# A change to a kernel

A Trainium2 kernel in raw Bass. Each change is traced through the code before it is run; then its result is given, and at the end why.

## The inputs

From the reference program:

~~~python
D_MODEL = 1024
BATCH = 1
SEQ = 512
DEPTH = 2
HEAD_DIM = 64
N_HEADS_A = 6
DILATED_PATTERNS = ((128, 1), (512, 4), (2048, 16))
N_HEADS_B = 6
Q_LORA_RANK = 384
KV_LORA_RANK = 256
QK_NOPE_DIM = 64
QK_ROPE_DIM = 32
V_HEAD_DIM = 64
ROPE_BASE = 10000.0
MLA_Q_BLOCK = 128
N_HEADS_C = 4
GRID_W = 64
NA_ROWS = 8
NA_COLS = 16
NA_COL_BLOCK = 16
NA_COL_SPAN = 32
WIDTH_A = N_HEADS_A * HEAD_DIM
WIDTH_B = N_HEADS_B * V_HEAD_DIM
WIDTH_C = N_HEADS_C * HEAD_DIM
MIX_WIDTH = WIDTH_A + WIDTH_B + WIDTH_C
SPLIT_SIZES = (WIDTH_A, WIDTH_A, WIDTH_A, Q_LORA_RANK, KV_LORA_RANK, QK_ROPE_DIM, WIDTH_C, WIDTH_C, WIDTH_C)
IN_COLS = sum(SPLIT_SIZES)
D_FF = 2816
N_EXPERTS = 8
TOP_K = 2
D_FF_EXPERT = 3584
MOE_BLOCK = 128
RMS_EPS = 1e-6
NEG_INF = -1e30
kernel_name = "hybrid_dilated_mla_neighbourhood_moe_encoder"
_drawn_inputs = setup_inputs
def setup_inputs(seed: int = 0) -> dict:
    key = jax.random.key(seed)
    ks = jax.random.split(key, 24)
    f32 = jnp.float32
    n_dense = (DEPTH + 1) // 2
    n_moe = DEPTH // 2
    res = (2 * DEPTH) ** -0.5
    def normal(k, shape, fan_in, gain=1.0):
        return jax.random.normal(k, shape, f32) * (gain * fan_in ** -0.5)
    def norm_gain(k, shape):
        return 1.0 + 0.02 * jax.random.normal(k, shape, f32)
    return {
        "x": jax.random.normal(ks[0], (BATCH, SEQ, D_MODEL), f32),
        "g_mix": norm_gain(ks[1], (DEPTH, D_MODEL)),
        "w_in": normal(ks[2], (DEPTH, D_MODEL, IN_COLS), D_MODEL),
        "g_q": norm_gain(ks[3], (DEPTH, Q_LORA_RANK)),
        "g_kv": norm_gain(ks[4], (DEPTH, KV_LORA_RANK)),
        "w_uq": normal(ks[5], (DEPTH, Q_LORA_RANK, N_HEADS_B * (QK_NOPE_DIM + QK_ROPE_DIM)), Q_LORA_RANK),
        "w_ukv": normal(ks[6], (DEPTH, KV_LORA_RANK, N_HEADS_B * (QK_NOPE_DIM + V_HEAD_DIM)), KV_LORA_RANK),
        "rpb": 0.1 * jax.random.normal(ks[7], (DEPTH, N_HEADS_C, 2 * NA_ROWS - 1, 2 * NA_COLS - 1), f32),
        "g_out_a": norm_gain(ks[8], (DEPTH, WIDTH_A)),
        "g_out_b": norm_gain(ks[9], (DEPTH, WIDTH_B)),
        "g_out_c": norm_gain(ks[10], (DEPTH, WIDTH_C)),
        "w_o": normal(ks[11], (DEPTH, MIX_WIDTH, D_MODEL), MIX_WIDTH, res),
        "g_ffn": norm_gain(ks[12], (DEPTH, D_MODEL)),
        "w1": normal(ks[13], (n_dense, D_MODEL, D_FF), D_MODEL),
        "w3": normal(ks[14], (n_dense, D_MODEL, D_FF), D_MODEL),
        "w2": normal(ks[15], (n_dense, D_FF, D_MODEL), D_FF, res),
        "w_router": normal(ks[16], (n_moe, D_MODEL, N_EXPERTS), D_MODEL),
        "e_w1": normal(ks[17], (n_moe, N_EXPERTS, D_MODEL, D_FF_EXPERT), D_MODEL),
        "e_w3": normal(ks[18], (n_moe, N_EXPERTS, D_MODEL, D_FF_EXPERT), D_MODEL),
        "e_w2": normal(ks[19], (n_moe, N_EXPERTS, D_FF_EXPERT, D_MODEL), D_FF_EXPERT, res),
        "g_final": norm_gain(ks[20], (D_MODEL,)),
    }
def setup_inputs(seed=0):
    import zlib
    import numpy as np
    out = dict(_drawn_inputs(seed))
    spreads = {}
    factors = {'g_q': 5.59,
     'g_kv': 3.313,
     'g_out_a': 4.992,
     'g_out_b': 4.04,
     'g_out_c': 5.026,
     'g_ffn': 3.173,
     'g_final': 2.965}
    for name, (base, spread) in spreads.items():
        noise = np.random.default_rng([zlib.crc32(name.encode()), seed]).standard_normal(out[name].shape)
        drawn = base * np.exp(spread * noise) if base else spread * noise
        out[name] = __import__('jax').numpy.asarray(drawn.astype(out[name].dtype))
    for name, factor in factors.items():
        out[name] = (out[name] * factor).astype(out[name].dtype)
    return out
~~~

## The kernel

This version passes the check below. Parts that the changes do not touch are left out, as marked.

~~~python
from contextlib import ExitStack
import concourse.bass as bass
from concourse import mybir
F32 = mybir.dt.float32
F32R = mybir.dt.float32r
U32 = mybir.dt.uint32
I32 = mybir.dt.int32
ALU = mybir.AluOpType
ACT = mybir.ActivationFunctionType
AX = mybir.AxisListType
P = 128
SEQ, D, LAYERS = 512, 1024, 2
NT = SEQ // P
ND = D // P
HD = 64
HA, HB, HC = 6, 6, 4
NH = HA + HB + HC
RQ, RKV, ROPE = 384, 256, 32
QKB = HD + ROPE
WA, WB, WC = HA * HD, HB * HD, HC * HD
IN_COLS = 3 * WA + RQ + RKV + ROPE + 3 * WC
COL_QA, COL_KA, COL_VA = 0, WA, 2 * WA
COL_B = 3 * WA
COL_QC = COL_B + RQ + RKV + ROPE
COL_KC, COL_VC = COL_QC + WC, COL_QC + 2 * WC
DB = RQ + RKV + ROPE
DFF = 2816
NE, DFE = 8, 3584
GRID, NAR, NAC = 64, 8, 16
EPS = 1e-6
NEG = -1e30
STRIP = 2 * SEQ - P
UNIT = 2 * P
NU = (2 * SEQ) // UNIT + NE - 1
PADW = 128
RING = 6144
T_ID = 0
T_EPS = T_ID + P
T_COS = T_EPS + 1
T_SIN = T_COS + NT * HB * 16
T_DIST = T_SIN + NT * HB * 16
T_AMASK = T_DIST + STRIP
T_CMASK = T_AMASK + STRIP
T_TRI = T_CMASK + GRID
T_ONES = T_TRI + P
T_UNIT = T_ONES + P
T_E = T_UNIT + NU * NE
T_W = T_E + NE
PAIRS = [("A", 0), ("A", 1), ("A", 2), ("B", 0), ("B", 1), ("B", 2), ("C", 0), ("C", 1)]
STEPS = NH * NT
FT = DFF // P
FE = DFE // P
ARENA = 25472
ROWS = 2 * D
FC = 4
CHUNKS = FE // FC
SLOTS = 7
SLOT = ND * FC * P
PARTS = 3 * CHUNKS
EHS = 4
GIVEN_GU, GIVEN_FREE, GIVEN_Y, GIVEN_TURN = FE, 4, 4, 2
Y_TURNS = {2: (0, 1), 4: (2, 3)}
CLASSES = [128, 132, 136, 140, 144, 148, 152, 156, 160, 168, 176, 184, 192, 208, 224, 256]
HIGH = -(1 << 12)
WS = 3
VS = 3
GROUPS = [(0, WA), (WA, WA + WB), (WA + WB, D)]
CH = DFF // UNIT
SLOPES = [2.0 ** (-8.0 * (h + 1) / HA) for h in range(HA)]
QSCALE = {"A": HD ** -0.5, "B": QKB ** -0.5, "C": HD ** -0.5}
ROT = 6
# ... lines 72 to 93 left out
def second_norm_jobs(l):
    j = []
    for t in range(NT + 2):
        j += [(("op", t, 1), "D")] if t < NT else []
        j += [(("h2", t - 1, i), "AD"[i]) for i in range(2)] if 1 <= t <= NT else []
        j += [(("lg", t - 2), "D")] if t >= 2 and l == LAYERS - 1 else []
    return j
def prep_jobs(p):
    if PAIRS[p][0] == "B":
        return [(("qk", p, w, i), "AD"[w]) for i in range(2) for w in range(2)]
    return [(("qk", p, w), "AD"[w]) for w in range(2)]
def prep_at(p, k):
    js = prep_jobs(p)
    at = [1, 2, 3, 4] if len(js) == 4 else [1, 3]
    return [js[at.index(k)]] if k in at else []
def dense_jobs():
    j = [((m, f), "AD"[m == "u"]) for f in range(FT) for m in ("g", "u")]
    j += [(("d", i, t), "D") for i in range(2) for t in range(NT)]
    return j
def moe_front_jobs():
    return [(("lt",), "D"), (("rk",), "D")]
def split_order():
    order = [("w", 0), ("w", 1), ("x", 0), ("w", 2), ("x", 1), ("x", 2), ("x", 3)]
    order += [("w", j) for j in range(WS, 2 * FT)] + [("h", 0), ("v", 0), ("v", 1)]
    for f in range(1, FT):
        order += [("h", f), ("v", f + 1)]
    return order + [("v", n) for n in range(FT + 1, 2 * FT)]
SPLITS = split_order()
def split_of(kind, j):
    return SPLITS.index((kind, j))
class Jobs:
    def __init__(self):
        self.at, self.who, self.nth, self.count = {}, [], [], {"A": 0, "D": 0, "X": 0}
# ... lines 127 to 137 left out
    def bank(self, *name):
        return self.at[name] % ROT
    def filled(self, *name):
        return self.at[name] + 1
    def emptied(self, *name):
        return self.nth[self.at[name]]
def trunk(nc, a):
    J = Jobs()
    ctx = ExitStack()
    with ctx:
        def sb(name, cols, dt=F32, rows=P):
            return ctx.enter_context(nc.sbuf_tensor(name, [rows, cols], dt))
        def sem(name):
            return ctx.enter_context(nc.semaphore(name))
        ps = ctx.enter_context(nc.psum_tensor("ps", [P, 8, 512], F32))
# ... lines 153 to 155 left out
        ring = sb("weight_ring", 2 * RING)
        gains = sb("gains", 3 * D + RQ + RKV)
        tab = sb("tables", T_W)
        small = sb("small", 256)
        A0_at = nc.sbuf_base
        A0 = sb("attention_arena", ARENA)
        off = [0]
        def part(n):
            s = off[0]
            off[0] += n
            assert off[0] <= ARENA, off[0]
            return A0[:, s:s + n]
# ... lines 168 to 182 left out
        on = lat[:, 0:NT * D].rearrange("p (t d) -> p t d", t=NT)
# ... lines 184 to 212 left out
        at = (FT + 22) * SEQ
# ... lines 214 to 216 left out
        rms = small[:, 12:24]
        rr = small[:, 24:36]
        mx = small[:, 36:40]
        nmx = small[:, 40:44]
        ls = small[:, 44:52].rearrange("p (b t) -> p b t", b=2)
        rl = small[:, 52:60].rearrange("p (b t) -> p b t", b=2)
        slot_at = [ring[:, SLOT * i:SLOT * (i + 1)] for i in range(3)] \
            + [A0[:, 4 * D + SLOT * i:4 * D + SLOT * (i + 1)] for i in range(SLOTS - 3)]
        gate_up = [v.rearrange("p (k c) -> p k c", k=ND) for v in slot_at]
        down = [v.rearrange("p (f c) -> p f c", f=FC) for v in slot_at]
        rows = A0[:, 0:ROWS].rearrange("p (b d) -> p b d", b=2)
        yrow = A0[:, ROWS:2 * ROWS].rearrange("p (b d) -> p b d", b=2)
        at = 4 * D + (SLOTS - 3) * SLOT
        yT = A0[:, at:at + ND * UNIT].rearrange("p (k s) -> p k s", k=ND)
        at += ND * UNIT
        eh = A0[:, at:at + EHS * UNIT].rearrange("p (f s) -> p f s", f=EHS)
        at += EHS * UNIT
        esil = A0[:, at:at + 2 * UNIT].rearrange("p (b s) -> p b s", b=2)
        at += 2 * UNIT
        logitT = A0[0:NE, at:at + SEQ]
        assert at + SEQ <= ARENA
        h4 = on
        XT = hT[:, 0:ND * UNIT].rearrange("p (k s) -> p k s", k=ND)
        back = A0[:, 0:8 * D].rearrange("p (n d) -> p n d", n=2 * NT)
        used = [0]
        def rt(*shape):
            n = 1
            for d in shape:
                n *= d
            v = gains[:, 2 * D + used[0]:2 * D + used[0] + n]
            used[0] += n
            return v.rearrange("p (a b) -> p a b", a=shape[0]) if len(shape) == 2 else v
        logit, top, lot0, lot1, both = (rt(NT, NE) for _ in range(5))
        pick = rt(NT * NE).bitcast(U32).rearrange("p (t e) -> p t e", t=NT)
        rank, hit = rt(NT, NE), rt(NT, NE)
        pickf, slotf = rt(NT, 2), rt(NT, 2)
        gap, eg, den, g0, g1 = (rt(NT) for _ in range(5))
        tile_cnt = rt(NT, NE)
        cnt, more, units, incl, excl, first, tot = (rt(NE) for _ in range(7))
        past, owns, left = rt(NU, NE), rt(NU, NE), rt(NU, NE)
        planf = rt(3 * NU + 2)
        plan = rt(3 * NU + 2).bitcast(I32)
        slot = rt(NT * 2).bitcast(U32)
        wr = rt(ND * NE).rearrange("p (k e) -> p k e", k=ND)
        rows_dram = nc.dram_tensor("rows_by_slot", [(NU + 2) * UNIT, D], F32).ap()
        y_dram = nc.dram_tensor("results_by_slot", [(NU + 1) * UNIT, D], F32).ap()
        pad_dram = nc.dram_tensor("padded_bias", [GRID, LAYERS * HC * 15, PADW], F32).ap()
        loaded = [sem("ring_loaded_0"), sem("ring_loaded_1")]
# ... lines 265 to 267 left out
        act_link = sem("act_order")
        rpb_in, pad_set, pad_out = sem("position_bias_loaded"), sem("pad_set"), sem("pad_stored")
        filled = sem("banks_filled")
        emptied = {"A": sem("banks_emptied_by_act"), "D": sem("banks_emptied_by_dve"), "X": sem("exponentials_done")}
# ... lines 272 to 276 left out
        pv_done = sem("head_steps_accumulated")
# ... lines 278 to 285 left out
        filled_before, router_in = sem("rows_filled_before_scatter"), sem("router_loaded")
        gates_sub, gates_exp, lots_ready = sem("gate_gap_ready"), sem("gate_exp_done"), sem("lots_ready")
        slots_ready, plan_ready, scattered = sem("slots_ready"), sem("plan_ready"), sem("rows_scattered")
        rows_in, slot_in = sem("unit_rows_loaded"), [sem(f"slot_loaded_{i}") for i in range(SLOTS)]
        turned, turn_out = sem("unit_turns_filled"), sem("unit_turns_emptied")
        gu_filled, e_silu, gu_free = sem("gate_up_filled"), sem("expert_silu_done"), sem("gate_up_banks_given")
        dn_done, y_out, y_stored = sem("down_steps_done"), sem("unit_results_emptied"), sem("results_stored")
        w2_used = sem("slices_of_w2_used")
        gathered = [sem(f"results_gathered_{t}") for t in range(NT)]
        final_gain, idle_set = sem("final_gain_loaded"), sem("idle_rows_set")
        entries = []
        def wsrc(ap, c0, n):
            return ap[:, c0:c0 + n].rearrange("(k p) c -> p k c", p=P)
        def entry(key, loads, last):
            entries.append((key, loads, last))
        for l in range(LAYERS):
# ... lines 302 to 322 left out
        n_of = {e[0]: n for n, e in enumerate(entries)}
# ... lines 324 to 328 left out
        def wview(key, i=0):
            n = n_of[key]
            o, k, c, _ = entries[n][1][i]
            s = (n % 2) * RING + o
            return ring[:, s:s + k * c].rearrange("p (k c) -> p k c", k=k)
        def layer_gains(l):
            return [(g_mix, a["g_mix"][l]), (g_ffn, a["g_ffn"][l]),
                    (g_out[:, 0:WA], a["g_out_a"][l]), (g_out[:, WA:WA + WB], a["g_out_b"][l]),
                    (g_out[:, WA + WB:], a["g_out_c"][l]), (g_q, a["g_q"][l]), (g_kv, a["g_kv"][l])]
        NG = 7
        block = ctx.enter_context(nc.Block())
        def parts_free(engine, kind, j):
            if kind == "w" and j >= WS:
                engine.wait_ge(filled, J.filled(0, "gu"[(j - WS) % 2], (j - WS) // 2))
            elif kind == "v" and j < VS:
                engine.wait_ge(filled, J.filled(0, "u", FT - 2 if j < 2 else FT - 1))
            elif kind == "v" and j - VS == FT - 1:
                engine.wait_ge(filled, J.filled(0, "d", 0, NT - 1))
            elif kind == "v":
                engine.wait_ge(w2_used, j - VS + 1 - (j - VS >= FT))
        @block.sync
        def _(sp):
            sp.dma_start(x3[:, 0, :], a["x"][0, 0:P, :]).then_inc(x_in[0], 16)
            sp.dma_start(tab[:, 0:T_COS], a["tables"][:, 0:T_COS]).then_inc(ident_in, 16)
            sp.dma_start(g_mix, a["g_mix"][0].partition_broadcast(P)).then_inc(mix_in, 16)
            sp.dma_start(x3[:, 1, :], a["x"][0, P:2 * P, :]).then_inc(x_in[1], 16)
            for n, (key, loads, last) in enumerate(entries):
                if n >= 2:
                    last_use = entries[n - 2][2]
                    if last_use[0] == "split":
                        sp.wait_ge(low_made, split_of(*last_use[1:]) + 1)
                    else:
                        sp.wait_ge(filled, J.filled(*last_use))
                for (o, k, c, src) in loads:
                    s = (n % 2) * RING + o
                    sp.dma_start(ring[:, s:s + k * c].rearrange("p (k c) -> p k c", k=k), src)\
                        .then_inc(loaded[n % 2], 16)
                if n == 0:
                    for t in range(2, NT):
                        sp.dma_start(x3[:, t, :], a["x"][0, t * P:(t + 1) * P, :]).then_inc(x_in[t], 16)
                    sp.dma_start(tab[:, T_COS:], a["tables"][:, T_COS:]).then_inc(tab_in, 16)
            sp.wait_ge(router_in, 16)
            L = LAYERS - 1
            sp.wait_ge(filled, J.filled(L, "h2", NT - 1, 1))
            def load_part(e, p):
                c, m = divmod(p, 3)
                if m < 2:
                    src = a[("e_w1", "e_w3")[m]][0][e][:, c * FC * P:(c + 1) * FC * P].rearrange("(k p) c -> p k c", p=P)
                    sp.dma_start(gate_up[p % SLOTS], src).then_inc(slot_in[p % SLOTS], 16)
                else:
                    src = a["e_w2"][0][e][c * FC * P:(c + 1) * FC * P, :].rearrange("(f p) c -> p f c", p=P)
                    sp.dma_start(down[p % SLOTS], src).then_inc(slot_in[p % SLOTS], 16)
            def slot_used(u, p):
                c, m = divmod(p, 3)
                sp.wait_ge(dn_done if m == 2 else gu_filled, u * FE + (c * FC + FC + GIVEN_GU))
            for p in range(SLOTS):
                load_part(0, p)
            sp.wait_ge(plan_ready, 1)
            n_units = sp.value_load(plan[0:1, 2 * NU:2 * NU + 1], min_val=1, max_val=NU)
            with sp.Fori(0, NU) as u:
                with sp.If(u < n_units):
                    e = sp.value_load(plan[0:1, bass.ds(u, 1)], min_val=0, max_val=NE - 1)
                    nxt = sp.value_load(plan[0:1, bass.ds(u + 2 * NU + 1, 1)], min_val=0, max_val=NE - 1)
                    for p in range(SLOTS, PARTS):
# ... lines 393 to 399 left out
                with sp.Else():
                    sp.dma_start(y_dram[bass.ds(u * UNIT + UNIT, UNIT), :], a["x"][0][0:UNIT, :]).then_inc(idle_set, 16)
            for t in range(NT):
                sp.wait_ge(fin_ready, t + 1)
                sp.dma_start(a["out"][0][t * P:(t + 1) * P, :], x3[:, t, :]).then_inc(out_done, 16)
            sp.wait_ge(out_done, 16 * NT)
        @block.gpsimd
        def _(pool):
# ... lines 408 to 416 left out
            pool.dma_start(pad_dram.rearrange("c r w -> r c w"),
                           padt.unsqueeze(1).to_broadcast([LAYERS * HC * 15, GRID, PADW])).then_inc(pad_out, 16)
            pool.wait_ge(pad_out, 16)
            halves = 0
            for l in range(LAYERS):
                for n in range(HA + HC):
                    if l and n == 0:
                        pool.wait_ge(filled, J.filled(0, "d", 1, NT - 1))
                    if l or n >= 2:
                        m = l * (HA + HC) + n - 2
# ... lines 427 to 437 left out
                    else:
# ... lines 439 to 447 left out
                        cm = tab[:, T_CMASK:T_CMASK + GRID].unsqueeze(1).to_broadcast([P, 14, GRID])
                        nc.gpsimd.tensor_tensor(b3, b3, cm, ALU.add).then_inc(strip_ready, 1)
                if l == 0:
                    for i in range((NU + 1) * UNIT // SEQ):
                        pool.dma_start(rows_dram[UNIT + i * SEQ:UNIT + (i + 1) * SEQ, :], a["x"][0]).then_inc(filled_before, 16)
                    pool.wait_ge(gains_free, 1)
                    for dst, src in layer_gains(1):
                        pool.dma_start(dst, src.partition_broadcast(P)).then_inc(gains_in, 16)
            pool.wait_ge(y_ready, LAYERS * NT)
            pool.dma_start(wr, a["w_router"][0].rearrange("(k p) e -> p k e", p=P)).then_inc(router_in, 16)
            pool.dma_start(g_mix, a["g_final"].partition_broadcast(P)).then_inc(final_gain, 16)
            pool.wait_ge(filled_before, 16 * ((NU + 1) * UNIT // SEQ))
            pool.wait_ge(h_ready, 2 * LAYERS * NT)
            pool.wait_ge(slots_ready, 1)
            for t in range(NT):
                for j in range(2):
                    pool.indirect_dma_start(rows_dram, bass.IndirectOffsetOnAxis(ap=slot[:, 2 * t + j:2 * t + j + 1], axis=0),
                                            h4[:, t, :], None).then_inc(scattered, 16)
            pool.wait_ge(plan_ready, 1)
            n_units = pool.value_load(plan[0:1, 2 * NU:2 * NU + 1], min_val=1, max_val=NU)
            pool.wait_ge(scattered, 16 * 2 * NT)
            pool.dma_start(rows, rows_dram[UNIT:2 * UNIT, :].rearrange("(b p) d -> p b d", p=P)).then_inc(rows_in, 16)
            with pool.Fori(0, NU) as u:
                with pool.If(u < n_units):
                    pool.wait_ge(turned, u * 8 + 4)
                    pool.dma_start(rows, rows_dram[bass.ds(u * UNIT + 2 * UNIT, UNIT), :]
                                   .rearrange("(b p) d -> p b d", p=P)).then_inc(rows_in, 16)
            pool.wait_ge(y_stored, n_units * 16 + 32)
            pool.sem_inc(idle_set, 16)
# ... lines 477 to 485 left out
        def _(pe):
            pe.wait_ge(ident_in, 16)
            def take(*name):
                n = J.at[name]
                if n >= ROT:
                    pe.wait_ge(emptied[J.who[n - ROT]], J.nth[n - ROT])
                return ps[:, n % ROT, :]
            def arrived(key):
                n = n_of[key]
                pe.wait_ge(loaded[n % 2], full_at[n])
            def emptied_upto(*name):
                pe.wait_ge(emptied[J.who[J.at[name]]], J.emptied(*name))
            def turn(job, srcs):
                b = take(*job)
                for i, s in enumerate(srcs):
                    w = s.shape[1]
                    last = nc.tensor.transpose(b[0:w, i * P:(i + 1) * P], s, ident)
                last.then_inc(filled, 1)
            def rows_times(job, lhsT, w, kt, t, c0, n):
                b = take(*job)
                for k in range(kt):
                    last = nc.tensor.matmul(b[:, 0:n], lhsT[:, k, t * P:(t + 1) * P], w[:, k, c0:c0 + n],
                                            start=(k == 0), stop=(k == kt - 1))
                last.then_inc(filled, 1)
            def cols_times(job, w, c0):
                b = take(*job)
                for k in range(ND):
                    last = nc.tensor.matmul(b[:, :], w[:, k, c0:c0 + P], hT3[:, k, :],
                                            start=(k == 0), stop=(k == ND - 1))
                last.then_inc(filled, 1)
            def parts_made(n):
                pe.wait_ge(low_made, n + 1)
                pe.wait_ge(high_made, n + 1)
            def norm_turn(l, name, t):
                rows = h4 if name == "h2" else mixed
                pe.wait_ge(h_ready, (2 * l + (name == "h2")) * NT + t + 1)
                for i in range(2):
                    turn((l, name, t, i), [rows[:, t, (4 * i + k) * P:(4 * i + k + 1) * P] for k in range(4)])
            def turned_rows_stored(l, name, t):
                emptied_upto(l, name, t, 0)
                emptied_upto(l, name, t, 1)
            def prep(l, name):
                p, w = name[1], name[2]
                kind, pp = PAIRS[p]
                if kind == "B":
                    h = 2 * pp + name[3]
                    src = kvn4 if w else qn4
                    turn((l,) + name, [src[:, t, h, 0:QKB] for t in range(NT)])
                    return
                key = (l, "qk" + kind)
                arrived(key)
                cols_times((l,) + name, wview(key), (WA if kind == "A" else WC) * w + P * pp)
            def logits(t):
                turned_rows_stored(LAYERS - 1, "h2", t)
                b = take(LAYERS - 1, "lg", t)
                for k in range(ND):
                    last = nc.tensor.matmul(b[0:NE, 0:P], wr[:, k, :], hT3[:, k, t * P:(t + 1) * P],
                                            start=(k == 0), stop=(k == ND - 1))
                last.then_inc(filled, 1)
            for l in range(LAYERS):
# ... lines 546 to 574 left out
                def scores(g):
                    h, t = divmod(g, NT)
                    p, i = divmod(h, 2)
                    kind = PAIRS[p][0]
                    rows = QKB if kind == "B" else HD
                    if t == 0:
                        for name, _ in prep_jobs(p):
                            emptied_upto(l, *name)
                    b = take(l, "S", g)
                    nc.tensor.matmul(b[:, :], qk5[0:rows, p % 2, 0, i, t * P:(t + 1) * P],
                                     qk5[0:rows, p % 2, 1, i, :], start=True, stop=True).then_inc(filled, 1)
# ... lines 586 to 638 left out
                if l == 0:
                    for j in range(2 * FT):
                        b = take(l, "gu"[j % 2], j // 2)
                        parts_made(max(split_of("w", j), split_of("x", NT - 1)))
                        for k in range(ND):
                            for w, xx in ((1, xh3), (0, xl3), (0, xh3)):
                                last = nc.tensor.matmul(b, w5[:, j % WS, w, k, :], xx[:, k, :],
                                                        start=(k == 0 and w == 1), stop=(k == ND - 1 and xx is xh3 and w == 0))
                        last.then_inc(filled, 1)
                    for i in range(2):
                        banks = []
                        def product(f, t):
                            v = v_parts[(i * FT + f) % VS]
                            parts = ((hl3[f], 0), (hh3[:, f, :], 1), (hh3[:, f, :], 0))
                            for n, (h, j) in enumerate(parts):
                                last = nc.tensor.matmul(banks[t], h[:, t * P:(t + 1) * P], v[:, j, :],
                                                        start=(f == 0 and n == 0), stop=(f == FT - 1 and n == 2))
                            return last
                        behind = VS if i else 0
                        for f in range(FT - behind):
                            parts_made(max(split_of("v", i * FT + f), split_of("h", f)))
                            for t in range(NT):
# ... lines 661 to 663 left out
                                if f == FT - 1:
                                    last.then_inc(filled, 1)
                                elif t == NT - 1:
                                    last.then_inc(w2_used, 1)
                        if behind:
                            parts_made(len(SPLITS) - 1)
                            for t in range(NT):
                                for f in range(FT - behind, FT):
                                    last = product(f, t)
                                last.then_inc(filled, 1)
            pe.sem_inc(gu_filled, GIVEN_GU)
            pe.sem_inc(dn_done, GIVEN_GU)
# ... lines 676 to 678 left out
            for t in range(NT):
                last = nc.tensor.transpose(b[:, t * NE:(t + 1) * NE], logitT[:, t * P:(t + 1) * P], ident[0:NE, 0:NE])
            last.then_inc(filled, 1)
            pe.wait_ge(lots_ready, 1)
            b = take(l, "rk")
            every = both.rearrange("p t e -> p (t e)")
            nc.tensor.matmul(b[:, 0:NT * NE], tri, every, start=True, stop=True)
            nc.tensor.matmul(b[:, P:P + NT * NE], ones, every, start=True, stop=True).then_inc(filled, 1)
            pe.wait_ge(plan_ready, 1)
            pe.wait_ge(emptied["D"], J.emptied(l, "rk"))
            n_units = pe.value_load(plan[0:1, 2 * NU:2 * NU + 1], min_val=1, max_val=NU)
            def rows_turned(i):
                for k in range(2):
                    for r in range(2):
                        last = nc.tensor.transpose(ps[:, 6 + i % 2, (2 * k + r) * P:(2 * k + r + 1) * P],
                                                   rows[:, r, (2 * i + k) * P:(2 * i + k + 1) * P], ident)
                last.then_inc(turned, 1)
            def next_rows_turned(u, i):
                pe.wait_ge(rows_in, u * 16 + 32)
                pe.wait_ge(turn_out, u * 8 + (4 + i + 3 + GIVEN_TURN))
                rows_turned(i)
            def results_turned(u, i):
                pe.wait_ge(y_out, u * 4 + GIVEN_Y)
                pe.wait_ge(turn_out, u * 8 + (i + 3 + GIVEN_TURN))
                for r in range(2):
                    for k in range(2):
                        last = nc.tensor.transpose(ps[:, 6 + i % 2, (2 * r + k) * P:(2 * r + k + 1) * P],
                                                   yT[:, 2 * i + k, r * P:(r + 1) * P], ident)
                last.then_inc(turned, 1)
            def part_in(u, p):
                pe.wait_ge(slot_in[p % SLOTS], (u * (PARTS // SLOTS) + (p // SLOTS + 1)) * 16)
            def gate_up_step(u, f, n):
                c, i = divmod(f, FC)
                pe.wait_ge(gu_free, u * FE + (f - 1 + GIVEN_FREE))
                for m in range(2):
                    if i == 0:
                        part_in(u, 3 * c + m)
                    w = gate_up[(3 * c + m) % SLOTS]
                    for k in range(ND):
                        last = nc.tensor.matmul(ps[:, f % 2, m * UNIT:m * UNIT + n], w[:, k, i * P:(i + 1) * P],
                                                XT[:, k, 0:n], start=(k == 0), stop=(k == ND - 1))
                last.then_inc(gu_filled, 1)
            def down_step(u, f, n):
                c, i = divmod(f, FC)
                if i == 0:
                    part_in(u, 3 * c + 2)
                if f == 0:
                    pe.wait_ge(y_out, u * 4 + GIVEN_Y)
                pe.wait_ge(gu_free, u * FE + (f + 1 + GIVEN_FREE))
                w = down[(3 * c + 2) % SLOTS]
                for d in range(ND):
                    at = (d % 2) * UNIT
                    last = nc.tensor.matmul(ps[:, 2 + d // 2, at:at + n], w[:, i, d * P:(d + 1) * P], eh[:, f % EHS, 0:n],
                                            start=(f == 0 and d % 2 == 0), stop=(f == FE - 1), skip_group_check=True)
                last.then_inc(dn_done, 1)
            def unit_body(u, n):
                pe.wait_ge(turn_out, u * 8 + (4 + GIVEN_TURN))
                for f in range(FE):
                    if f == FE - 1:
# ... lines 738 to 744 left out
                    if f:
                        down_step(u, f - 1, n)
                next_rows_turned(u, 2)
                next_rows_turned(u, 3)
                down_step(u, FE - 1, n)
                return back
            pe.wait_ge(rows_in, 16)
            for i in range(4):
                pe.wait_ge(turn_out, i - 1 + GIVEN_TURN)
                rows_turned(i)
            at_unit = pe.alloc_register("unit")
            only_pe = [mybir.EngineType.PE]
            def body_of(n):
                return f"unit_of_up_to_{n}"
            pe.reg_mov(at_unit, 0)
            pe.addr_align(256, offset=0, max_nops=0)
# ... lines 761 to 784 left out
        def _(act):
            def bank(*name):
                act.wait_ge(filled, J.filled(*name))
                return ps[:, J.bank(*name), :]
            def copy_out(dst, job, n=512):
                nc.scalar.copy(dst, bank(*job)[:, 0:n]).then_inc(emptied["A"], 1)
            roots = [0, 0]
            def root(n):
                roots[0] += 1
                act.wait_ge(sq_done, roots[0])
                nc.scalar.activation(rms[:, 0:n], ssq[:, 0:n], ACT.Sqrt).then_inc(rms_ready, 1)
            links = [0]
            def square(src, col, scratch=hr[:, 1, :]):
                n = src.shape[1]
                if links[0]:
                    act.wait_ge(act_link, links[0])
                links[0] += 1
                nc.scalar.activation(scratch[:, 0:n], src, ACT.Square, scale=n ** -0.5,
                                     accum_out=ssq[:, col:col + 1]).then_inc(act_link, 1)
            def own_root(c0, c1):
                roots[1] += 1
                act.wait_ge(act_link, links[0])
                nc.scalar.activation(rms[:, c0:c1], ssq[:, c0:c1], ACT.Sqrt, bias=eps).then_inc(rms_ready, 1)
            def x_root(t, *scratch):
                square(x3[:, t, :], t, *scratch)
                own_root(t, t + 1)
            def group(l, i):
                c0, c1 = GROUPS[i]
                act.wait_ge(o_out, l * NH + c1 // HD)
                for t in range(NT):
                    square(on[:, t, c0:c1], 3 * t + i)
            act.wait_ge(ident_in, 16)
            def split(job):
                l, name, t, i = job
                return hT3[:, 4 * i:4 * i + 4, t * P:(t + 1) * P]
            def prep(l, name):
                p, w = name[1], name[2]
                kind, pp = PAIRS[p]
                if kind == "B":
                    b = bank(l, *name)
                    nc.scalar.copy(qk5[0:QKB, p % 2, 0, name[3], :], b[0:QKB, :]).then_inc(emptied["A"], 1)
                    return
                b = bank(l, *name)
                for i in range(2):
                    last = nc.scalar.mul(qk5[0:HD, p % 2, 0, i, :], b[i * HD:(i + 1) * HD, :], QSCALE[kind])
                last.then_inc(emptied["A"], 1)
            def prep_mine(js, l):
                for name, who in js:
                    if who == "A":
                        prep(l, name)
            def first_norm_turned(l, t):
                if t < NT:
                    copy_out(split((l, "hT", t, 0)), (l, "hT", t, 0))
                if t:
                    copy_out(cn[:, t - 1, 0:RQ], (l, "cb", t - 1, 0), RQ)
            def second_norm_turned(l, t):
                copy_out(split((l, "h2", t, 0)), (l, "h2", t, 0))
                if l == 0:
                    high_part("x", t)
            def high_part(kind, j):
                if (kind, j) not in SPLITS:
                    return
                n = split_of(kind, j)
                act.wait_ge(masked, n + 1)
                if kind in "xh":
                    act.wait_ge(low_made, n + 1)
                else:
                    parts_free(act, kind, j)
                dst = {"x": lambda: xh3[:, :, j * P:(j + 1) * P], "w": lambda: w5[:, j % WS, 0, :, :],
                       "h": lambda: hh3[:, j, :], "v": lambda: v_parts[j % VS][:, 0, :]}[kind]()
                src = high[:, n % 2] if kind in "xw" else high[:, n % 2].rearrange("p k c -> p (k c)")[:, 0:SEQ]
                nc.scalar.copy(dst, src).then_inc(high_made, 1)
            def expo(l, g):
                h, t = divmod(g, NT)
                act.wait_ge(nmax_ready, l * STEPS + g + 1)
                if l * STEPS + g >= 3:
                    ll, gg = divmod(l * STEPS + g - 3, STEPS)
                    act.wait_ge(filled, J.filled(ll, "PT", gg))
                if t == 0 and l * NH + h >= 2:
                    act.wait_ge(o_out, l * NH + h - 1)
                src = ps[:, J.bank(l, "S", g), :] if PAIRS[h // 2][0] == "B" else sc[:, g % 2, :]
                nc.scalar.activation(pr[:, g % 3, :], src, ACT.Exp, bias=nmx[:, g % 4:g % 4 + 1],
                                     accum_out=ls[:, h % 2, t:t + 1]).then_inc(emptied["X"], 1)
            for l in range(LAYERS):
# ... lines 869 to 891 left out
                for g in range(STEPS):
                    if g % 2 == 0:
                        b = bank(l, "PT", g)
                        if l * STEPS + g >= 2:
                            act.wait_ge(pv_done, l * STEPS + g - 1)
                        nc.scalar.copy(pt[:, 0, :], b).then_inc(emptied["A"], 1)
                    if g + 2 < STEPS:
# ... lines 899 to 903 left out
                group(l, 2)
                own_root(0, 3 * NT)
                for t in range(NT):
                    copy_out(split((l, "yT", t, 0)), (l, "yT", t, 0))
                for t in range(NT):
                    act.wait_ge(emptied["D"], J.emptied(l, "op", t, 1))
                    x_root(t, A0[:, NT * D:NT * D + D])
                    if l == 0 and t < WS:
                        high_part("w", t)
                    if t:
                        second_norm_turned(l, t - 1)
                second_norm_turned(l, NT - 1)
                if l == 0:
# ... lines 917 to 934 left out
            def rows_out(u, i, before):
                act.wait_ge(turned, u * 8 + (before + i + 1))
                nc.scalar.copy(XT[:, 2 * i:2 * i + 2, :], ps[:, 6 + i % 2, :]).then_inc(turn_out, 1)
            def results_out(u, i):
                act.wait_ge(turned, u * 8 + (4 + i + 1))
                if i == 0:
                    act.wait_ge(y_stored, u * 16 + 16)
                nc.scalar.copy(yrow[:, :, 2 * P * i:2 * P * (i + 1)],
                               ps[:, 6 + i % 2, :].rearrange("p (r c) -> p r c", r=2)).then_inc(turn_out, 1)
                if i == 3:
                    act.wait_ge(turn_out, u * 8 + (8 + GIVEN_TURN))
                    act.dma_start(y_dram[bass.ds(u * UNIT, UNIT), :].rearrange("(b p) d -> p b d", p=P), yrow)\
                        .then_inc(y_stored, 16)
            for i in range(4):
                rows_out(0, i, 0)
            with act.Fori(0, NU) as u:
                with act.If(u < n_units):
                    for f in range(FE):
                        act.wait_ge(gu_filled, u * FE + (f + 1 + GIVEN_GU))
                        act.wait_ge(gu_free, u * FE + (f - 1 + GIVEN_FREE))
                        nc.scalar.activation(esil[:, f % 2, :], ps[:, f % 2, 0:UNIT], ACT.Silu).then_inc(e_silu, 1)
                        for i in Y_TURNS.get(f, ()):
                            results_out(u, i)
# ... lines 958 to 965 left out
        def _(dve):
            links = [0]
            def link(ins):
                links[0] += 1
                ins.then_inc(dve_link, 1)
                dve.wait_ge(dve_link, links[0])
            def bank(*name):
                dve.wait_ge(filled, J.filled(*name))
                return ps[:, J.bank(*name), :]
            def copy_out(dst, job, n=512):
                nc.vector.tensor_copy(dst, bank(*job)[:, 0:n]).then_inc(emptied["D"], 1)
            def square(src, scratch, col, width):
                link(nc.vector.tensor_tensor_reduce(scratch, src, src, 1.0 / width, 0.0, ALU.mult, ALU.add,
                                                    ssq[:, col:col + 1]))
            roots = [0]
            def roots_in(c0, c1):
                roots[0] += 1
                dve.wait_ge(rms_ready, roots[0])
                link(nc.vector.reciprocal(rr[:, c0:c1], rms[:, c0:c1]))
            def inverse(n):
                nc.vector.tensor_scalar(ssq[:, 0:n], ssq[:, 0:n], EPS, None, ALU.add).then_inc(sq_done, 1)
                roots_in(0, n)
            def norm_rows(l, name, gain, ready, between):
                out = h4 if name == "h2" else mixed
                def normed(t):
                    roots_in(t, t + 1)
                    nc.vector.scalar_tensor_tensor(out=out[:, t, :], in0=x3[:, t, :], scalar=rr[:, t:t + 1],
                                                   in1=gain, op0=ALU.mult, op1=ALU.mult).then_inc(h_ready, 1)
                if name == "h2":
                    for t in range(NT + 2):
# ... lines 996 to 1053 left out
            def head_out(l, h):
                p, i = divmod(h, 2)
                kind, pp = PAIRS[p]
                dve.wait_ge(emptied["X"], l * STEPS + NT * h + NT)
                link(nc.vector.reciprocal(rl[:, h % 2, :], ls[:, h % 2, :]))
                dve.wait_ge(pv_done, l * STEPS + NT * h + NT)
                c = ROPE if kind == "B" else HD * i
                o = ps[:, ROT + h % 2, :].rearrange("p (t c) -> p t c", t=NT)[:, :, c:c + HD]
                r = rl[:, h % 2, :].unsqueeze(2).to_broadcast([P, NT, HD])
                nc.vector.tensor_tensor(on[:, :, h * HD:(h + 1) * HD], o, r, ALU.mult).then_inc(o_out, 1)
            def rotate(x1, x2, cos, sin, n):
                w = [sc_flat[:, i * 384:i * 384 + n * 16].rearrange("p (n c) -> p n c", c=16) for i in range(2)]
                w += [st_flat[:, i * 384:i * 384 + n * 16].rearrange("p (n c) -> p n c", c=16) for i in range(2)]
                for dst, s, f in ((w[0], x1, cos), (w[1], x2, sin), (w[2], x1, sin), (w[3], x2, cos)):
                    last = nc.vector.tensor_tensor(dst, s, f, ALU.mult)
                link(last)
                nc.vector.tensor_tensor(x1, w[0], w[1], ALU.subtract)
                return nc.vector.tensor_tensor(x2, w[2], w[3], ALU.add)
            sc_flat = soft[:, 5 * SEQ:7 * SEQ]
            st_flat = soft[:, 3 * SEQ:5 * SEQ]
            def add_to_x(l, job, t, i):
                xs = x3[:, t, 512 * i:512 * i + 512]
                nc.vector.tensor_tensor(xs, bank(l, *job), xs, ALU.add).then_inc(emptied["D"], 1)
# ... lines 1077 to 1109 left out
            def attention_added(t):
                add_to_x(l, ("op", t, 1), t, 1)
                if l == 0 and t < WS:
                    low_part("w", t)
            def second_norm_between(t):
                if 1 <= t <= NT:
                    copy_out(hT3[:, 4:8, (t - 1) * P:t * P], (l, "h2", t - 1, 1))
                    if l == 0:
                        low_part("x", t - 1)
                if t >= 2 and l == LAYERS - 1:
                    logits_out(t - 2)
            def logits_out(t):
                V.tensor_copy(logitT[:, t * P:(t + 1) * P], bank(LAYERS - 1, "lg", t)[0:NE, 0:P])\
                    .then_inc(emptied["D"], 1)
            tt, V = nc.vector.tensor_tensor, nc.vector
            for l in range(LAYERS):
                def latent(t):
                    copy_out(cn[:, t, RQ:DB], (l, "cb", t, 1), RKV + ROPE)
# ... lines 1128 to 1160 left out
                        nc.vector.tensor_copy(kv[:, :, QKB:160], b[:, :, 1, :]).then_inc(emptied["D"], 1)
# ... lines 1162 to 1179 left out
                        nc.vector.tensor_copy(pt[:, 1, :], b).then_inc(emptied["D"], 1)
# ... lines 1181 to 1225 left out
            link(last)
            tt(gap, top[:, :, 1], top[:, :, 0], ALU.subtract).then_inc(gates_sub, 1)
            link(V.tensor_copy(pickf, pick[:, :, 0:2]))
            eno = tab[:, T_E:T_E + NE].unsqueeze(1).to_broadcast([P, NT, NE])
            for j, lot in enumerate((lot0, lot1)):
                last = tt(lot, eno, pickf[:, :, j:j + 1].to_broadcast([P, NT, NE]), ALU.is_equal)
            link(last)
            tt(both, lot0, lot1, ALU.add).then_inc(lots_ready, 1)
            dve.wait_ge(gates_exp, 1)
            link(V.tensor_scalar(den, eg, 1.0, None, ALU.add))
            link(V.reciprocal(g0, den))
            link(tt(g1, eg, g0, ALU.mult))
            b = bank(l, "rk")
            V.tensor_copy(rank, b[:, 0:NT * NE].rearrange("p (t e) -> p t e", t=NT))
            V.tensor_copy(tile_cnt, b[:, P:P + NT * NE].rearrange("p (t e) -> p t e", t=NT)).then_inc(emptied["D"], 1)
            dve.wait_ge(emptied["D"], J.emptied(l, "rk"))
            for t in range(1, NT):
                link(tt(tile_cnt[:, t, :], tile_cnt[:, t, :], tile_cnt[:, t - 1, :], ALU.add))
            tt(rank[:, 1:, :], rank[:, 1:, :], tile_cnt[:, 0:NT - 1, :], ALU.add)
            link(V.tensor_copy(cnt, tile_cnt[:, NT - 1, :]))
            V.tensor_scalar(more, cnt, float(UNIT), None, ALU.is_gt)
            link(V.tensor_scalar(units, cnt, 0.0, None, ALU.is_gt))
            link(tt(units, units, more, ALU.add))
            link(V.tensor_scalar(units[:, 0:1], units[:, 0:1], 1.0, None, ALU.max))
            link(V.tensor_tensor_scan(incl, tab[:, T_ONES:T_ONES + NE], units, 0.0, ALU.mult, ALU.add))
# ... lines 1251 to 1253 left out
            for j, lot in enumerate((lot0, lot1)):
                link(tt(hit, lot, rank, ALU.mult))
                link(V.tensor_reduce(slotf[:, :, j], hit, AX.X, ALU.add))
            V.tensor_scalar(slot, slotf.rearrange("p t j -> p (t j)"), float(UNIT), None, ALU.add).then_inc(slots_ready, 1)
            unit = tab[:, T_UNIT:T_UNIT + NU * NE].rearrange("p (u e) -> p u e", u=NU)
            def over(v):
                return v.unsqueeze(1).to_broadcast([P, NU, NE])
# ... lines 1261 to 1275 left out
            dve.wait_ge(plan_ready, 1)
            dve.wait_ge(emptied["D"], J.emptied(l, "rk"))
            V.memset(yT.rearrange("p k s -> p (k s)"), 0.0).then_inc(y_out, GIVEN_Y)
            dve.sem_inc(gu_free, GIVEN_FREE)
            n_units = dve.value_load(plan[0:1, 2 * NU:2 * NU + 1], min_val=1, max_val=NU)
            with dve.Fori(0, NU) as u:
                with dve.If(u < n_units):
                    for f in range(FE):
                        dve.wait_ge(e_silu, u * FE + (f + 1))
                        dve.wait_ge(dn_done, u * FE + (f - EHS + 1 + GIVEN_GU))
                        tt(eh[:, f % EHS, :], ps[:, f % 2, UNIT:2 * UNIT], esil[:, f % 2, :], ALU.mult).then_inc(gu_free, 1)
                    dve.wait_ge(dn_done, u * FE + (FE + GIVEN_GU))
                    dve.wait_ge(turned, u * 8 + 8)
                    for i in range(4):
                        V.tensor_copy(yT[:, 2 * i:2 * i + 2, :].rearrange("p k s -> p (k s)"), ps[:, 2 + i, :]).then_inc(y_out, 1)
# ... lines 1291 to 1306 left out
    tab = np.zeros((P, T_W), np.float32)
# ... lines 1308 to 1311 left out
    for at, f in ((T_COS, np.cos), (T_SIN, np.sin)):
# ... lines 1313 to 1327 left out
_INS = ["x", "g_mix", "w_in", "g_q", "g_kv", "w_uq", "w_ukv", "rpb", "g_out_a", "g_out_b", "g_out_c", "w_o",
        "g_ffn", "w1", "w3", "w2", "w_router", "e_w1", "e_w3", "e_w2", "g_final"]
def kernel(**inputs):
# ... lines 1331 to 1336 left out
    for name in _INS + ["tables"]:
        v = shape_tables() if name == "tables" else _np.ascontiguousarray(inputs[name])
        arrays[f"in_{name}_dram"] = v
        aps[name] = nc.dram_tensor(f"in_{name}_dram", v.shape, _mybir.dt.from_np(v.dtype), kind="ExternalInput").ap()
    aps["out"] = nc.dram_tensor("out_0_dram", (1, SEQ, D), F32, kind="ExternalOutput").ap()
# ... lines 1342 to 1345 left out
~~~

## The check

Each version is built for the chip and then run in the instruction-level simulator with its race detector on. The run must end, and the outputs must be finite and agree with the reference within bounds. A version can fail by a data race, a semaphore race, a deadlock, NaN or inf, wrong values, a read of memory that it has not written, or a refusal by the build. The simulator fills memory that was never written with NaN and refuses most reads of bytes that still belong to an earlier tile.

## Change 1, to the kernel above

~~~diff
--- before.py
+++ after.py
@@ -220,8 +220,8 @@
         nmx = small[:, 40:44]
         ls = small[:, 44:52].rearrange("p (b t) -> p b t", b=2)
         rl = small[:, 52:60].rearrange("p (b t) -> p b t", b=2)
-        slot_at = [ring[:, SLOT * i:SLOT * (i + 1)] for i in range(3)] \
-            + [A0[:, 4 * D + SLOT * i:4 * D + SLOT * (i + 1)] for i in range(SLOTS - 3)]
+        slot_at = [A0[:, 4 * D + SLOT * i:4 * D + SLOT * (i + 1)] for i in range(SLOTS - 3)] \
+            + [ring[:, SLOT * i:SLOT * (i + 1)] for i in (2, 1, 0)]
         gate_up = [v.rearrange("p (k c) -> p k c", k=ND) for v in slot_at]
         down = [v.rearrange("p (f c) -> p f c", f=FC) for v in slot_at]
         rows = A0[:, 0:ROWS].rearrange("p (b d) -> p b d", b=2)
@@ -234,8 +234,9 @@
         esil = A0[:, at:at + 2 * UNIT].rearrange("p (b s) -> p b s", b=2)
         at += 2 * UNIT
         logitT = A0[0:NE, at:at + SEQ]
-        assert at + SEQ <= ARENA
+        assert at + SEQ <= ARENA and EHS == NT
         h4 = on
+        hot = A0[:, at - 2 * UNIT - EHS * UNIT:at - 2 * UNIT].rearrange("p (t s) -> p t s", t=NT)
         XT = hT[:, 0:ND * UNIT].rearrange("p (k s) -> p k s", k=ND)
         back = A0[:, 0:8 * D].rearrange("p (n d) -> p n d", n=2 * NT)
         used = [0]
@@ -255,6 +256,7 @@
         cnt, more, units, incl, excl, first, tot = (rt(NE) for _ in range(7))
         past, owns, left = rt(NU, NE), rt(NU, NE), rt(NU, NE)
         planf = rt(3 * NU + 2)
+        hot_at = rt(NT)
         plan = rt(3 * NU + 2).bitcast(I32)
         slot = rt(NT * 2).bitcast(U32)
         wr = rt(ND * NE).rearrange("p (k e) -> p k e", k=ND)
@@ -292,6 +294,7 @@
         dn_done, y_out, y_stored = sem("down_steps_done"), sem("unit_results_emptied"), sem("results_stored")
         w2_used = sem("slices_of_w2_used")
         gathered = [sem(f"results_gathered_{t}") for t in range(NT)]
+        hot_ready = sem("places_in_first_unit_ready")
         final_gain, idle_set = sem("final_gain_loaded"), sem("idle_rows_set")
         entries = []
         def wsrc(ap, c0, n):
@@ -367,9 +370,7 @@
                     for t in range(2, NT):
                         sp.dma_start(x3[:, t, :], a["x"][0, t * P:(t + 1) * P, :]).then_inc(x_in[t], 16)
                     sp.dma_start(tab[:, T_COS:], a["tables"][:, T_COS:]).then_inc(tab_in, 16)
-            sp.wait_ge(router_in, 16)
             L = LAYERS - 1
-            sp.wait_ge(filled, J.filled(L, "h2", NT - 1, 1))
             def load_part(e, p):
                 c, m = divmod(p, 3)
                 if m < 2:
@@ -381,8 +382,15 @@
             def slot_used(u, p):
                 c, m = divmod(p, 3)
                 sp.wait_ge(dn_done if m == 2 else gu_filled, u * FE + (c * FC + FC + GIVEN_GU))
-            for p in range(SLOTS):
+            sp.wait_ge(pv_done, LAYERS * STEPS)
+            for p in range(SLOTS - 3):
                 load_part(0, p)
+            assert n_of[(L, "o", 0)] % 2 == 1
+            sp.wait_ge(filled, J.filled(L, "op", NT - 1, 0))
+            load_part(0, SLOTS - 3)
+            sp.wait_ge(filled, J.filled(L, "op", NT - 1, 1))
+            load_part(0, SLOTS - 2)
+            load_part(0, SLOTS - 1)
             sp.wait_ge(plan_ready, 1)
             n_units = sp.value_load(plan[0:1, 2 * NU:2 * NU + 1], min_val=1, max_val=NU)
             with sp.Fori(0, NU) as u:
@@ -466,7 +474,6 @@
             pool.wait_ge(plan_ready, 1)
             n_units = pool.value_load(plan[0:1, 2 * NU:2 * NU + 1], min_val=1, max_val=NU)
             pool.wait_ge(scattered, 16 * 2 * NT)
-            pool.dma_start(rows, rows_dram[UNIT:2 * UNIT, :].rearrange("(b p) d -> p b d", p=P)).then_inc(rows_in, 16)
             with pool.Fori(0, NU) as u:
                 with pool.If(u < n_units):
                     pool.wait_ge(turned, u * 8 + 4)
@@ -684,8 +691,18 @@
             every = both.rearrange("p t e -> p (t e)")
             nc.tensor.matmul(b[:, 0:NT * NE], tri, every, start=True, stop=True)
             nc.tensor.matmul(b[:, P:P + NT * NE], ones, every, start=True, stop=True).then_inc(filled, 1)
+            pe.wait_ge(emptied["D"], J.emptied(l, "rk"))
+            for i in range(4):
+                pe.wait_ge(turn_out, i - 1 + GIVEN_TURN)
+                for k in range(2):
+                    for t in range(NT):
+                        if i == 0 and k == 0:
+                            pe.wait_ge(hot_ready, t + 1)
+                        last = nc.tensor.matmul(ps[:, 6 + i % 2, k * UNIT:(k + 1) * UNIT],
+                                                h4[:, t, (2 * i + k) * P:(2 * i + k + 1) * P], hot[:, t, :],
+                                                start=(t == 0), stop=(t == NT - 1))
+                last.then_inc(turned, 1)
             pe.wait_ge(plan_ready, 1)
-            pe.wait_ge(emptied["D"], J.emptied(l, "rk"))
             n_units = pe.value_load(plan[0:1, 2 * NU:2 * NU + 1], min_val=1, max_val=NU)
             def rows_turned(i):
                 for k in range(2):
@@ -694,7 +711,7 @@
                                                    rows[:, r, (2 * i + k) * P:(2 * i + k + 1) * P], ident)
                 last.then_inc(turned, 1)
             def next_rows_turned(u, i):
-                pe.wait_ge(rows_in, u * 16 + 32)
+                pe.wait_ge(rows_in, u * 16 + 16)
                 pe.wait_ge(turn_out, u * 8 + (4 + i + 3 + GIVEN_TURN))
                 rows_turned(i)
             def results_turned(u, i):
@@ -748,10 +765,6 @@
                 next_rows_turned(u, 3)
                 down_step(u, FE - 1, n)
                 return back
-            pe.wait_ge(rows_in, 16)
-            for i in range(4):
-                pe.wait_ge(turn_out, i - 1 + GIVEN_TURN)
-                rows_turned(i)
             at_unit = pe.alloc_register("unit")
             only_pe = [mybir.EngineType.PE]
             def body_of(n):
@@ -1241,7 +1254,12 @@
             dve.wait_ge(emptied["D"], J.emptied(l, "rk"))
             for t in range(1, NT):
                 link(tt(tile_cnt[:, t, :], tile_cnt[:, t, :], tile_cnt[:, t - 1, :], ALU.add))
-            tt(rank[:, 1:, :], rank[:, 1:, :], tile_cnt[:, 0:NT - 1, :], ALU.add)
+            link(tt(rank[:, 1:, :], rank[:, 1:, :], tile_cnt[:, 0:NT - 1, :], ALU.add))
+            place = tab[:, T_DIST + SEQ:T_DIST + SEQ + UNIT]
+            link(tt(hot_at, rank[:, :, 0], place[:, 0:1].to_broadcast([P, NT]), ALU.add))
+            for t in range(NT):
+                V.tensor_scalar(hot[:, t, :], place, hot_at[:, t:t + 1], both[:, t, 0:1], ALU.is_equal, ALU.mult)\
+                    .then_inc(hot_ready, 1)
             link(V.tensor_copy(cnt, tile_cnt[:, NT - 1, :]))
             V.tensor_scalar(more, cnt, float(UNIT), None, ALU.is_gt)
             link(V.tensor_scalar(units, cnt, 0.0, None, ALU.is_gt))
~~~

### Trace

1. The hunks in order:
- `slot_at`: slots 0 to 3 are now in `A0`, and slots 4, 5, 6 become ring thirds 2, 1, 0.
- `hot`: a new view over the bytes of `eh`.
- `hot_at`: four new columns in the `gains` scratch.
- `hot_ready`: a new semaphore.
- SP: the waits on `router_in` and on `filled` for the last `h2` are removed. Four parts now load after `pv_done`, one after `op` column half 0, and two after half 1.
- Pool: the first `rows` load is removed.
- PE: products of `h4` and `hot` into banks 6 and 7 replace the first transposes, and the `rows_in` count falls by 16.
- DVE: `rank` is now linked, and `hot_at` and `hot` are computed.

2. Slot addresses. `SLOT` = 8·4·128 = 4096 columns and `4 * D` = 4096. In `A0`, slot 0 is columns 4096:8192, slot 1 is 8192:12288, slot 2 is 12288:16384 and slot 3 is 16384:20480. The ring has 12288 columns: slot 4 is 8192:12288, slot 5 is 4096:8192 and slot 6 is 0:4096.

3. Ring release. Ring halves are 0:6144 and 6144:12288. The new assert puts `(L, "o", 0)` at an odd index, so in half 1. Slot 4 lies wholly in half 1 and loads after `filled` reaches `op, NT-1, 0`. PE completes matmuls in program order, so its reads of that half are over. Slots 5 and 6 touch half 0 and wait for `op, NT-1, 1`. The entry list is left out, but the assert and the two waits agree with each other.

4. Arena release. The removed wait was `sp.wait_ge(filled, J.filled(L, "h2", NT - 1, 1))`. It came after the whole second norm. The new wait is `sp.wait_ge(pv_done, LAYERS * STEPS)`, which is 2·64 = 128, the last attention step. Which accesses of `A0[:, 4096:20480]` come after that step?
- The softmax buffers and `pt` have been read by PE when `pv_done` is 128.
- The normalised rows `on` are written by `head_out` after the same semaphore. They are `lat[:, 0:NT * D]`; the address of `lat` is left out.
- ACT, in every layer, runs `x_root(t, A0[:, NT * D:NT * D + D])` after the output projection.

5. That last access, with numbers. `NT * D` = 4096, so the scratch is `A0[:, 4096:5120]`. `x_root` calls `square(x3[:, t, :], t, *scratch)`, and `square` runs `nc.scalar.activation(scratch[:, 0:n], src, ACT.Square, ...)` with n = 1024. It therefore writes all of columns 4096:5120, four times per layer. The loop stands directly in `for l in range(LAYERS)`, before the printed `if l == 0:`, so layer 1 executes it.

6. Does anything order these writes against `load_part(0, 0)`? The load writes `gate_up[0]`, columns 4096:8192, and SP issues it once `pv_done` is 128. ACT waits before each Square on `emptied["D"]` for `op, t, 1` and on `act_link`. Neither counter follows the DMA. The DMA's completion is `slot_in[0]`, which ACT does not wait for here; PE reads it in `part_in` much later. In the other direction, SP waits for nothing that ACT raises after Square.
   - `op, t, 1` for layer 1 needs the last head's `o_out`, the group roots, the `yT` turns and the projection, all after `pv_done` = 128. The DMA is therefore free to run before or beside these writes.
   - At t = 0 the Square output can land over the first 1024 columns of the expert weights, or the weights can land over the scratch. At t = 3 the same holds.

   In the earlier version this region's loads waited for the last `h2` turn. That turn needs `h_ready`, which needs `rms_ready` from the fourth `own_root`, which waits for `act_link` of the Square. That chain is what went away. The result is two unordered writes to the same SBUF bytes.

7. Effect on values. `gate_up[0]` has k-major rows of 512 columns, so columns 0:1024 are k = 0 and 1 of `e_w1`. If the DMA finishes first, those become squares of `x3` and the first expert's gate is wrong. The detector meets the unordered pair earlier than any output comparison.

8. `hot` bytes. `at` for `logitT` is 4096 + 16384 + 2048 + 1024 + 512 = 24064. `hot` is 24064 − 512 − 1024 = 22528 up to 23552, exactly `eh`. It overlaps neither `yT` (20480:22528) nor `logitT`. DVE writes `eh` for unit 0 only after `e_silu`, which follows `gu_filled` from PE, after the `hot` products. The reuse is ordered.

9. `gains` scratch. With NU = 1024/256 + 7 = 11, the total is 790 columns including the four new ones, against 1664 available. There is room.

10. Products. `h4[:, t, 128 columns]` is the stationary operand and `hot[:, t, :]` the moving one. The output is 128×256 at `k * UNIT`, in half of bank 6 or 7. Does the start of k = 1 harm k = 0? It clears the bank's written bits but not its data, and the k = 0 group is already complete. ACT's `rows_out` copies `XT[:, 2 * i:2 * i + 2, :]`, the same layout. `turn_out` waits run i − 1 + 2 = 1, 2, 3, 4; the left-out lines supply the given count as before.

11. DVE additions. `hot_at` is linked before its use as a pointer scalar, and `both` was waited on through `rk`. PE waits `hot_ready` 1 to 4. The values of `place` come from `shape_tables`, which is left out. A table linear along the row gives equality at column = rank, and ranks of 256 or more match nothing.

12. `rows_in` count. Pool's load in unit u is now increment u + 1, matching `u * 16 + 16`. It waits `turned` ≥ 4 and sits after `scattered`, so it does not overtake the reads of `h4`.
    - The removed first load also carried `scattered` to PE and hence to ACT. ACT's `results_out(0, i)` writes `yrow`, columns 2048:4096, perhaps before the scatters finish reading `h4`. The initial increment of `y_stored` and the address of `lat` are not printed, so this stays open.

13. Weighing. The certain fault is step 6: SP's load of slot 0 and ACT's Square scratch both write `A0[:, 4096:5120]` in layer 1 with no semaphore path either way, on every schedule. The `yrow` question comes later and is only possible. Wrong gate values would be a consequence of the same pair. The forecast is a report of a data race in the arena during the second norm.

Verdict before the run: it fails with a data race (chance of passing: 4 in 100).

### Result

The version failed with a data race.

~~~text
RaceCondition: Single-core race (core 0)
WRITE(attention_arena) without proper synchronization with prior op WRITE(attention_arena) that updates slot_loaded_0 to 16, but this WRITE only waited on slot_loaded_0 >= 0. The prior op is SDMA packets on HWDGE queue of SP (qSPDynamicHW) engines 0,1,2,3,4,5,6,7,8,9,10,11,12,13,14,15 (#51 on engine 0).
Prior Instruction I-136 :  SP DMACopy wait:S[head_steps_accumulated]>=128 out=[dt.float32@attention_arena_set+4096:[[25472, 128], [512, 8], [1, 512]]] in=[dt.float32@in_e_w1_dram_set:[[3584, 128], [458752, 8], [1, 512]]] queue=qSPDynamicHW mode=Copy oob_is_err=True cce_op=AluOpType.bypass single_packet=False ant_dge_precooked=True  update:S[slot_loaded_0]+=16
Current Instruction I-21390 : ACT Activation wait:S[act_order]>=36 out=[dt.float32@attention_arena_set+4096:[[25472, 128], [1, 1024]], dt.float32@small_set:[[256, 128], [1, 1]]] in=[dt.float32@x_rows_set:[[4096, 128], [1, 1024]], 0, 0.03125, 0] func=ActivationFunctionType.Square  update:S[act_order]++1
~~~

## Trying a fix

Steps 4 to 6 found this fault: instruction I-136, part 0's load after `head_steps_accumulated` 128, and I-21390, layer 1's first Square scratch, both write column 4096. That 4096-column range should be slot 3, loaded after `h_ready` 16. Step 12's `yrow` needs its own wait on `scattered`.

~~~diff
--- before.py
+++ after.py
@@ -221,5 +221,5 @@
         ls = small[:, 44:52].rearrange("p (b t) -> p b t", b=2)
         rl = small[:, 52:60].rearrange("p (b t) -> p b t", b=2)
-        slot_at = [A0[:, 4 * D + SLOT * i:4 * D + SLOT * (i + 1)] for i in range(SLOTS - 3)] \
+        slot_at = [A0[:, 4 * D + SLOT * i:4 * D + SLOT * (i + 1)] for i in (1, 2, 3, 0)] \
             + [ring[:, SLOT * i:SLOT * (i + 1)] for i in (2, 1, 0)]
         gate_up = [v.rearrange("p (k c) -> p k c", k=ND) for v in slot_at]
@@ -384,5 +384,5 @@
                 sp.wait_ge(dn_done if m == 2 else gu_filled, u * FE + (c * FC + FC + GIVEN_GU))
             sp.wait_ge(pv_done, LAYERS * STEPS)
-            for p in range(SLOTS - 3):
+            for p in range(SLOTS - 4):
                 load_part(0, p)
             assert n_of[(L, "o", 0)] % 2 == 1
@@ -392,4 +392,6 @@
             load_part(0, SLOTS - 2)
             load_part(0, SLOTS - 1)
+            sp.wait_ge(h_ready, 2 * LAYERS * NT)
+            load_part(0, SLOTS - 4)
             sp.wait_ge(plan_ready, 1)
             n_units = sp.value_load(plan[0:1, 2 * NU:2 * NU + 1], min_val=1, max_val=NU)
@@ -953,4 +955,5 @@
                 if i == 0:
                     act.wait_ge(y_stored, u * 16 + 16)
+                    act.wait_ge(scattered, 16 * 2 * NT)
                 nc.scalar.copy(yrow[:, :, 2 * P * i:2 * P * (i + 1)],
                                ps[:, 6 + i % 2, :].rearrange("p (r c) -> p r c", r=2)).then_inc(turn_out, 1)
~~~

The last `h_ready` follows `rms_ready` and thus every Square, so slot 3 loads after the scratch writes; six parts still load early. The scatter count is 8 · 16 = 128 and needs nothing from the expert loop, so the ACT wait cannot deadlock. What remains is a hidden access to columns 8192:20480 after attention, the omitted slot reloads and final gather, or wrong values in `place`. These rest on omitted lines, but a pass is likelier than not. Chance of passing: 77 in 100.

The patched version passed the check.

The run confirms that the patched version has no reported race; it was not run on a chip. It cures the slot fault and gives up the earliest load of one part of seven. A wait on layer 1's last `rms_ready` would also order the Squares. "needs its own wait on `scattered`" is a guess: the address of `lat` is not printed, and no run tested that hunk alone.

## Why change 1 failed

The deciding rule comes from the code and the message: a write by SP's DMA and a write by ACT to the same bytes need a semaphore path in one direction. Before the change, the wait for the last `h2` turn supplied it.

A chip would be harmed. The Trainium skill's architecture overview says that engines synchronize only through semaphores, so squares can replace the first 1024 columns of slot 0, which hold the k = 0 and 1 rows of the `e_w1` part.

The trace in hindsight. Steps 5 and 6 decided it, and they hold: the writer, the range 4096:5120 and the lost chain through `h2`. Recounted: the scratch total is 790 of 1664 columns, and `hot` is 22528:23552.

Step 12 left a second doubt open, that `yrow` writes may overtake scatters reading `h4`. Neither run settles it, and the address of `lat` is not printed. The patched version adds `act.wait_ge(scattered, 16 * 2 * NT)`, which closes it if the two overlap.

Steps 3, 10 and 11 leaned in part on left-out lines: the entry list, the initial `turn_out` count and `shape_tables`.

To carry over. When a prefetch is moved ahead of an old wait, list every later access to the destination bytes, scratch outputs nobody reads included, and check that none relied on the wait that was removed.
